# A change to a kernel

A Trainium2 kernel in raw Bass. Each change is traced through the code before it is run; then its result is given, and at the end why.

## The inputs

From the reference program:

~~~python
D_MODEL = 2048
BATCH = 1
SEQ = 256
DEPTH = 1
DEC_BATCH = 8
DEC_SEQ = 4
PAST_LEN = 2048
PAGE_SIZE = 128
A_HEADS = 8
A_DK = 128
A_DV = 128
A_KEY_WIDTH = A_HEADS * A_DK
A_WIDTH = A_HEADS * A_DV
HGRN_CHUNK = 64
B_HEADS = 16
B_KV_HEADS = 4
B_GROUP = B_HEADS // B_KV_HEADS
B_HD = 64
B_WIDTH = B_HEADS * B_HD
B_KV_WIDTH = B_KV_HEADS * B_HD
WINDOW = 128
ATTN_SCALE = 1.0 / math.sqrt(B_HD)
NEG_LOGIT = -1e30
LB_FLOOR = 1e-20
N_BUCKETS = 32
MAX_DISTANCE = 128
MIX_WIDTH = A_WIDTH + B_WIDTH
SPLIT_POINTS = (A_KEY_WIDTH,
                2 * A_KEY_WIDTH,
                2 * A_KEY_WIDTH + A_WIDTH,
                2 * A_KEY_WIDTH + 2 * A_WIDTH,
                2 * A_KEY_WIDTH + 2 * A_WIDTH + B_WIDTH,
                2 * A_KEY_WIDTH + 2 * A_WIDTH + B_WIDTH + B_KV_WIDTH)
IN_WIDTH = 2 * A_KEY_WIDTH + 2 * A_WIDTH + B_WIDTH + 2 * B_KV_WIDTH
D_FF = ((8 * D_MODEL // 3 + 255) // 256) * 256
RMS_EPS = 1e-6
_drawn_inputs = setup_inputs
def setup_inputs(seed: int = 0) -> dict:
    key = jax.random.key(seed)
    ks = jax.random.split(key, 20)
    w = min(WINDOW, PAST_LEN)
    def nrm(k, shape, scale):
        return scale * jax.random.normal(k, shape, jnp.float32)
    return {
        'x_prompt': nrm(ks[0], (BATCH, SEQ, D_MODEL), 1.0),
        'x_sample': nrm(ks[1], (DEC_BATCH, DEC_SEQ, D_MODEL), 1.0),
        'cache_k': nrm(ks[2], (DEPTH, DEC_BATCH, w, B_KV_HEADS, B_HD), 1.0),
        'cache_v': nrm(ks[3], (DEPTH, DEC_BATCH, w, B_KV_HEADS, B_HD), 1.0),
        'state_hgrn': nrm(ks[4], (DEPTH, DEC_BATCH, A_HEADS, A_DK, A_DV), 0.5),
        'norm_mix': 1.0 + nrm(ks[5], (DEPTH, D_MODEL), 0.02),
        'w_in': nrm(ks[6], (DEPTH, D_MODEL, IN_WIDTH), D_MODEL ** -0.5),
        'lower_bounds': 1.0 + nrm(ks[7], (DEPTH, A_KEY_WIDTH), 0.1),
        'hgrn_norm': 1.0 + nrm(ks[8], (DEPTH, A_DV), 0.02),
        'q_norm': 1.0 + nrm(ks[9], (DEPTH, B_HD), 0.02),
        'k_norm': 1.0 + nrm(ks[10], (DEPTH, B_HD), 0.02),
        'attn_sinks': nrm(ks[11], (DEPTH, B_HEADS), 0.5),
        'rel_bias_table': nrm(ks[12], (N_BUCKETS, B_HEADS), 0.5),
        'w_out': nrm(ks[13], (DEPTH, MIX_WIDTH, D_MODEL), MIX_WIDTH ** -0.5),
        'norm_ffn': 1.0 + nrm(ks[14], (DEPTH, D_MODEL), 0.02),
        'w_gate': nrm(ks[15], (DEPTH, D_MODEL, D_FF), D_MODEL ** -0.5),
        'w_up': nrm(ks[16], (DEPTH, D_MODEL, D_FF), D_MODEL ** -0.5),
        'w_down': nrm(ks[17], (DEPTH, D_FF, D_MODEL), D_FF ** -0.5),
    }
def setup_inputs(seed=0):
    import zlib
    import numpy as np
    out = dict(_drawn_inputs(seed))
    spreads = {}
    factors = {'hgrn_norm': 6.212, 'q_norm': 26.227, 'attn_sinks': 82.73, 'norm_ffn': 4.018}
    for name, (base, spread) in spreads.items():
        noise = np.random.default_rng([zlib.crc32(name.encode()), seed]).standard_normal(out[name].shape)
        drawn = base * np.exp(spread * noise) if base else spread * noise
        out[name] = __import__('jax').numpy.asarray(drawn.astype(out[name].dtype))
    for name, factor in factors.items():
        out[name] = (out[name] * factor).astype(out[name].dtype)
    return out
~~~

## The kernel

This version passes the check below. Parts that the changes do not touch are left out, as marked.

~~~python
import math
from contextlib import ExitStack
import numpy as np
import concourse.bass as bass
from concourse import mybir
F32 = mybir.dt.float32
F32R = mybir.dt.float32r
U8 = mybir.dt.uint8
ALU = mybir.AluOpType
ACT = mybir.ActivationFunctionType
AX = mybir.AxisListType
P = 128
# ... lines 13 to 17 left out
T = TP + TS
# ... lines 19 to 45 left out
S_AT = 14
# ... lines 47 to 52 left out
S_HN = 45
# ... lines 54 to 56 left out
KEYS_FIRST = [8, 9, 0, 1, 2, 3, 4, 5, 6, 7]
# ... lines 58 to 86 left out
def layer_kernel(nc, x_prompt, x_sample, cache_k, cache_v, state_hgrn, norm_mix, w_in, lower_bounds, hgrn_norm,
# ... lines 88 to 98 left out
    with ExitStack() as ctx:
        def sb(name, shape, dt=F32):
            return ctx.enter_context(nc.sbuf_tensor(name, shape, dt))
        def sem(name):
            return ctx.enter_context(nc.semaphore(name))
# ... lines 104 to 157 left out
        ms_q = reg_qkf[:, 0:8 * T]
        ms_k = reg_qkf[:, 14 * T:16 * T]
        ms_h = reg_qkf[:, 16 * T:24 * T]
# ... lines 161 to 215 left out
        rt_done = sem("rt_done")
# ... lines 217 to 224 left out
        qk_root = sem("qk_root")
        qk_normed = sem("qk_normed")
# ... lines 227 to 259 left out
        sp_copied = sem("sp_copied")
        so_done = sem("so_done")
        so_copied = sem("so_copied")
        lb_sub = sem("lb_sub")
        lb_exp = sem("lb_exp")
        f_sig = sem("f_sig")
        k_made = sem("k_made")
        q_sig = sem("q_sig")
        q_made = sem("q_made")
        i_copied = sem("i_copied")
        g_sig = sem("g_sig")
        g_made = sem("g_made")
        v_t = sem("v_t")
        v_tokd = sem("v_tokd")
        lv_done = sem("lv_done")
        lv_kept = sem("lv_kept")
        lv_next = sem("lv_next")
        at_zero = sem("at_zero")
        s0_in = [sem(f"s0_in{i}") for i in range(4)]
        kv_t = sem("kv_t")
        kv_copied = sem("kv_copied")
        v_owned = sem("v_owned")
        sm_o = sem("sm_o")
        sm_own = sem("sm_own")
        o_taken = sem("o_taken")
        own_taken = sem("own_taken")
        o_t = sem("o_t")
        sm_oc = sem("sm_oc")
        sm_st = sem("sm_st")
        s0_new = sem("s0_new")
        s0_out = [sem(f"s0_out{i}") for i in range(4)]
        po_done = sem("po_done")
        po_copied = sem("po_copied")
        ktp_done = sem("ktp_done")
        ktp_copied = sem("ktp_copied")
        ps_done = sem("ps_done")
        ps_copied = sem("ps_copied")
        ps_out = sem("ps_out")
# ... lines 298 to 303 stand in the diff
        hl_done = sem("hl_done")
        x_added = sem("x_added")
        sq2_done = sem("sq2_done")
        ssq2_done = sem("ssq2_done")
        xgh_done = sem("xgh_done")
        xgl_done = sem("xgl_done")
        rstd2_done = sem("rstd2_done")
        gate_scaled = sem("gate_scaled")
        gate_silu = sem("gate_silu")
        gate_ready = sem("gate_ready")
        inner_done = sem("inner_done")
        innerh_done = sem("innerh_done")
        innerl_done = sem("innerl_done")
        down_added = sem("down_added")
        yt_done = sem("yt_done")
        yt_copied_a = sem("yt_copied_a")
        yt_copied_v = sem("yt_copied_v")
        y_out = sem("y_out")
        outs = sem("outs")
        n_outs = [0]
        def out_dma(eng, dst, src):
            eng.dma_start(dst, src).then_inc(outs, 16)
            n_outs[0] += 1
        block = ctx.enter_context(nc.Block())
        def units_through(s):
            return s + 1 if s < S_O else U_O + 2 * (s - S_O + 1)
        def units_ffn(c, i, down):
            if down:
                return U_FFN + 8 * (min(c + 2, NCH)) \
                    + 16 * c + 4 * (i + 1)
            if c < 2:
                return U_FFN + 8 * c + i + 1
            return U_FFN + 8 * c + 16 * (c - 1) + i + 1
        def gu_slab(c):
            return S_FFN + 8 * c + 4 * max(c - 1, 0)
        def dn_slab(c):
            return S_FFN + 8 * min(c + 2, NCH) + 4 * c
        def ffn_walk(gate_up, down):
# ... lines 342 to 504 left out
        def _(act):
            seq = [0]
            def link(ins):
                seq[0] += 1
                ins.then_inc(act_seq, 1)
                act.wait_ge(act_seq, seq[0])
# ... lines 511 to 533 left out
            def root(n, rows):
                act.wait_ge(ms_done, n)
                nc.scalar.activation(rows, rows, ACT.Sqrt).then_inc(rt_done, 1)
            def lower_bound():
                act.wait_ge(lb_sub, 1)
                nc.scalar.activation(lbs[:, 2, :], lbs[:, 1, :], ACT.Exp).then_inc(lb_exp, 1)
            def evacuate(s):
                if s < S_F:
                    if s < 10:
                        act.wait_ge(qkv_done, s + 1)
                        if s >= 2:
                            act.wait_ge(qk_ssq, s - 1)
                        src = reg_g[:, s, :] if s < 8 else kvT[:, s - 8, :]
                        nc.scalar.activation(tmp[:, s % 2, :], src, ACT.Square).then_inc(qk_sq, 1)
                elif s < S_Q:
                    h = s - S_F
                    act.wait_ge(z_made, h + 1)
                    nc.scalar.activation(k_a[:, h, :], f_a[:, h, :], ACT.Sigmoid, scale=-1.0)
                    nc.scalar.activation(f_a[:, h, :], f_a[:, h, :], ACT.Sigmoid).then_inc(f_sig, 1)
                elif s < S_I:
                    h = s - S_Q
                    act.wait_ge(z_made, AH + h + 1)
                    if h >= 2:
                        act.wait_ge(q_made, h - 1)
                    nc.scalar.activation(sig[:, h % 2, :], q_a[:, h, :], ACT.Sigmoid).then_inc(q_sig, 1)
                elif s < S_G:
                    h = s - S_I
                    if h == 0:
                        act.wait_ge(so_done, 1)
                    if h >= 2:
                        act.wait_ge(v_t, h - 1)
                    act.wait_ge(is_made, h + 1)
                    nc.scalar.activation(iT[:, h % 2, 0:TP], acc[bank_in(s)][:, 0:TP], ACT.Copy).then_inc(i_copied, 1)
                elif s < S_O:
                    h = s - S_G
                    act.wait_ge(z_made, 2 * AH + h + 1)
                    if h >= 2:
# ... lines 571 to 577 stand in the diff
                        nc.scalar.activation(k_both[HD * half:HD * half + HD, k, :], src, ACT.Copy)\
                            .then_inc(k_copied, 1)
            def token_major():
                act.wait_ge(vk_t, 1)
                nc.scalar.activation(v_tok[:, 0:2, :], mx[:, 0, :].rearrange("p (j c) -> p j c", j=2), ACT.Copy)\
                    .then_inc(vk_tok, 1)
                act.wait_ge(vk_t, 2)
                act.wait_ge(spilled, 16)
                nc.scalar.activation(k_tok[:, 0, :], mx[:, 2, 0:256], ACT.Copy)
                nc.scalar.activation(v_tok[0:TS, 2, :], mx[0:TS, 1, 0:256], ACT.Copy).then_inc(vk_tok, 1)
                nc.scalar.activation(k_tok[0:TS, 1, :], mx[0:TS, 1, 256:512], ACT.Copy).then_inc(vk_tok, 1)
            def exps(n):
                j = n % 2
                cols = slice(0, 2 * WIN) if j else slice(WIN, 2 * WIN)
                act.wait_ge(sc_max, n + 1)
                nc.scalar.activation(st[:, n % 2, 2, :], st[:, n % 2, 2, :], ACT.Exp)
                for h in range(G):
                    sc = scores[:, n % 2, h, cols]
                    ins = nc.scalar.activation(sc, sc, ACT.Exp, bias=st[:, n % 2, 1, h:h + 1],
                                               accum_out=st[:, n % 2, 3, h:h + 1])
                ins.then_inc(sc_exp, 1)
            def probs_copy(n):
                j = n % 2
                act.wait_ge(pt_done, n + 1)
                if n >= 1:
                    act.wait_ge(pv_done, n)
                for blk in range(1 - j, 2):
                    ins = nc.scalar.activation(probs_t[:, blk], mx[:, 2 + blk, :].rearrange("p (h t) -> p h t", h=G),
                                               ACT.Copy)
                ins.then_inc(pt_copied, 1)
            def out_high(n):
                k, j = divmod(n, 2)
                act.wait_ge(pv_done, n + 1)
# ... lines 611 to 616 stand in the diff
                        src = reg_g[HD * (g % 2):HD * (g % 2) + HD, 2 * k + g // 2, TP:T]
                        dst = q_rows[HD * (k % 2):HD * (k % 2) + HD, k, :, LB * g:LB * g + LB]
                        nc.scalar.activation(dst, src.rearrange("p (b l) -> p b l", b=NB), ACT.Copy)\
                            .then_inc(qr_done, 1)
                act.wait_ge(sc_biased, 2 * KVH)
                for n in range(2):
                    nc.scalar.activation(kT_cache[:, n, :, WIN:NK], kvT[:, 0:2, TP:T], ACT.Copy).then_inc(kn_copied, 1)
            def s_exps():
                act.wait_ge(ss_max, 1)
                nc.scalar.activation(s_st[:, 2, :], s_st[:, 2, :], ACT.Exp)
                for b in range(NB):
                    ins = nc.scalar.activation(s_scores[:, b, :], s_scores[:, b, :], ACT.Exp,
                                               bias=s_st[:, 1, b:b + 1], accum_out=s_st[:, 3, b:b + 1])
                ins.then_inc(ss_exp, 1)
            def s_probs_copy(n):
                act.wait_ge(sp_t, n + 1)
                nc.scalar.activation(s_probs_t[:, 4 * n:4 * n + 4, :],
                                     mx[:, 2 * n, :].rearrange("p (b m) -> p b m", b=4), ACT.Copy)
                nc.scalar.activation(s_new_t[:, 4 * n:4 * n + 4, :],
                                     mx[0:TS, 2 * n + 1, :].rearrange("p (b m) -> p b m", b=4), ACT.Copy)\
                    .then_inc(sp_copied, 1)
            def s_out_copy():
                act.wait_ge(so_done, 1)
                src = mx[0:HD, 0, :].rearrange("p (k b m) -> p k b m", k=KVH, b=NB)
                dst = s_out.rearrange("p (k m) (b l) -> p k m b l", k=KVH, b=NB)
                for g in range(G):
                    ins = nc.scalar.activation(dst[HD * (g % 2):HD * (g % 2) + HD, :, g // 2],
                                               src[:, :, :, LB * g:LB * g + LB], ACT.Copy)
                ins.then_inc(so_copied, 1)
                act.wait_ge(so_copied, 1)
                nc.scalar.activation(mix_h[:, :, TP:T], s_out, ACT.Copy).then_inc(so_copied, 1)
            def v_copy(h):
                if h == 0:
                    act.wait_ge(outs, 16 * TOKEN_OUTS)
                act.wait_ge(v_t, h + 1)
                for j in range(2):
                    ins = nc.scalar.activation(v_a[:, j, P * h:P * h + P], sp_bank[0][:, P * j:P * j + P], ACT.Copy,
# ... lines 654 to 674 left out
            def h_squares(heads):
# ... lines 676 to 678 left out
                for h in heads:
# ... lines 680 to 682 left out
            def h_high(heads):
                act.wait_ge(unit_done, S_O)
                for h in heads:
                    act.wait_ge(h_gated, h + 1)
                    nc.scalar.activation(act_h[:, h, :], q_a[:, h, :], ACT.Copy).then_inc(hh_done, 1)
# ... lines 688 to 710 left out
            for s in range(S_FFN):
                if 0 <= s - S_AT < 8:
                    high(s - 1 + WH, units_through(s - 1))
                if 0 <= s - S_AT - 2 < 8:
                    out_high(s - S_AT - 2)
                if 0 <= s - S_AT < 8:
                    exps(s - S_AT)
                    evacuate(s - 1)
                if 0 <= s - S_AT - 1 < 8:
                    probs_copy(s - S_AT - 1)
                if s == S_LB:
                    lower_bound()
                if s == S_QKN - 2:
                    root(2, ms_q)
                if s == S_QKN - 1:
                    root(3, ms_k)
                if s == S_QKN:
                    k_halves()
                if s == S_QKN + 1:
                    token_major()
                if s == S_SA - 1:
                    q_to_rows()
                if s == S_SA + 2:
                    s_exps()
                if s == S_SA + 4:
                    s_probs_copy(0)
                    s_probs_copy(1)
                    s_out_copy()
                if 0 <= s - S_PO < 4:
                    prompt_out_copy(2 * (s - S_PO))
                    prompt_out_copy(2 * (s - S_PO) + 1)
                if 0 <= s - S_VT < AH:
                    v_copy(s - S_VT)
                if s in (S_SM + 4, S_SM + 8):
                    sampled_out_copy((s - S_SM) // 4 - 1)
                if s in (S_SM, S_SM + 4):
                    sampled_keys_copy((s - S_SM) // 4)
                if 0 <= s - S_PS < 4:
                    prompt_state_copies(s - S_PS)
                if s == S_HN:
                    h_squares(range(2, 6))
# ... lines 752 to 759 stand in the diff
                    evacuate(s)
                if s == S_HN - 1:
                    h_squares(range(0, 2))
                if s >= S_FFN - 4:
                    for m in (2 * (s - S_FFN + 4), 2 * (s - S_FFN + 4) + 1):
                        x2_high(m)
                if s < S_FFN - 1:
                    high(s + WH, units_through(s))
            for m in range(8, KD):
                x2_high(m)
            high(S_FFN - 1 + WH, U_FFN)
            root(5, rstd2)
            def gate_up(c):
                for i in range(GU):
                    t, up = divmod(i, 2)
                    n = c * FC + t
                    if not up:
                        act.wait_ge(gate_scaled, n + 1)
                        nc.scalar.activation(tmp[:, 2 + t % 2, :], tmp[:, t % 2, :], ACT.Silu).then_inc(gate_silu, 1)
                    else:
                        act.wait_ge(inner_done, n + 1)
                        nc.scalar.activation(mix_h[:, FC * (c % 2) + t, :], tmp[:, 4 + t % 2, :], ACT.Copy)\
                            .then_inc(innerh_done, 1)
                    ahead(gu_slab(c) + i, units_ffn(c, i, False))
            def ahead(s, units):
                if s + WH >= N_SLABS:
                    return
                high(s + WH, units)
            def down(c):
                for i in range(DN):
                    ahead(dn_slab(c) + i, units_ffn(c, i, True))
            def y_copies(q):
                act.wait_ge(yt_done, q + 1)
                for j in (0, 2):
                    rows = P if j < 2 else TS
                    nc.scalar.activation(xtok[0:rows, j, 512 * q:512 * q + 512], mx[0:rows, j, :], ACT.Copy)\
                        .then_inc(yt_copied_a, 1)
# ... lines 797 to 800 left out
        def _(dve):
            seq = [0]
            def link(ins):
                seq[0] += 1
                ins.then_inc(dve_seq, 1)
                dve.wait_ge(dve_seq, seq[0])
# ... lines 807 to 812 left out
            def mean_square(rows, ps, width, n):
                nc.vector.tensor_scalar(rows, ps, 1.0 / width, EPS, ALU.mult, ALU.add).then_inc(ms_done, 1)
                dve.wait_ge(rt_done, n)
            def norm1():
# ... lines 817 to 838 left out
                link(nc.vector.reciprocal(rs, rs))
# ... lines 840 to 845 left out
            def lower_bound():
                x, d, e, r = (lbs[:, n, :] for n in range(4))
                link(nc.vector.tensor_copy(r, x))
                nc.vector.tensor_tensor(d, x, r, ALU.subtract).then_inc(lb_sub, 1)
                dve.wait_ge(lb_exp, 1)
                link(nc.vector.reciprocal(r, e))
                link(nc.vector.tensor_tensor(e, e, r, ALU.mult))
                link(nc.vector.tensor_tensor(e, e, e, ALU.subtract))
                link(nc.vector.tensor_scalar(x, e, LB_FLOOR, None, ALU.max))
                link(nc.vector.tensor_scalar(d, e, -1.0, 1.0, ALU.mult, ALU.add))
# ... lines 856 to 858 left out
            def bias_of_rows():
                dve.wait_ge(lut_done, 2)
                nc.vector.tensor_copy(s_bias, mx[:, 2, 0:132])
                nc.vector.tensor_copy(head_g[:, 3:4], mx[:, 2, 132:133]).then_inc(lut_copied, 1)
                link(nc.vector.tensor_scalar(head_g[:, 0:1], head_g[:, 0:1], SCALE, None, ALU.mult))
            def evacuate(s):
                ps = acc[bank_in(s)][:, 0:T]
                dve.wait_ge(unit_done, s + 1)
                if S_I <= s < S_G:
                    nc.vector.tensor_tensor(i_s[:, s - S_I, :], ps[:, TP:T], rstd1[:, TP:T], ALU.mult)\
                        .then_inc(is_made, 1)
                    return
                if s < S_F:
                    dst = reg_g[:, s, :] if s < 8 else kvT[:, s - 8, :]
                elif s < S_Q:
                    dst = f_a[:, s - S_F, :]
                elif s < S_I:
                    dst = q_a[:, s - S_Q, :]
                else:
                    dst = reg_g[:, s - S_G, :]
                nc.vector.tensor_tensor(dst, ps, rstd1[:, :], ALU.mult).then_inc(qkv_done if s < S_F else z_made, 1)
            def finish(s):
                if S_F <= s < S_Q:
                    h = s - S_F
                    dve.wait_ge(f_sig, h + 1)
                    nc.vector.tensor_scalar(f_a[:, h, :], f_a[:, h, :], lbs[:, 1, h:h + 1], lbs[:, 0, h:h + 1],
                                            ALU.mult, ALU.add)
                    nc.vector.tensor_scalar(k_a[:, h, :], k_a[:, h, :], lbs[:, 1, h:h + 1], None, ALU.mult)\
                        .then_inc(k_made, 1)
                elif S_Q <= s < S_I:
                    h = s - S_Q
                    dve.wait_ge(q_sig, h + 1)
                    nc.vector.tensor_tensor(q_a[:, h, :], q_a[:, h, :], sig[:, h % 2, :], ALU.mult).then_inc(q_made, 1)
                elif S_G <= s < S_O:
                    h = s - S_G
                    dve.wait_ge(g_sig, h + 1)
                    nc.vector.tensor_tensor(reg_g[:, h, :], reg_g[:, h, :], sig[:, h % 2, :], ALU.mult)\
                        .then_inc(g_made, 1)
            def qk_mean(i):
                dst = ms_q[:, T * i:T * i + T] if i < 8 else ms_k[:, T * (i - 8):T * (i - 7)]
# ... lines 899 to 913 stand in the diff
                k, j = divmod(n, 2)
                cols = slice(0, 2 * WIN) if j else slice(WIN, 2 * WIN)
                width = 2 * WIN if j else WIN
                sc = scores[:, n % 2, :, cols]
                mneg, es = st[:, n % 2, 1, :], st[:, n % 2, 2, :]
                dve.wait_ge(sc_done, n + 1)
                dve.wait_ge(bias_in[k % 2], 64 * (k // 2 + 1))
                if n >= 2:
                    dve.wait_ge(pt_done, n - 1)
                ps = mx[:, 0:2, :].rearrange("p a (b s) -> p (a b) s", b=2)[:, :, 0:width]
                nc.vector.tensor_tensor(sc, ps, bias_buf[k % 2][:, :, cols], ALU.add).then_inc(sc_biased, 1)
                dve.wait_ge(sc_biased, n + 1)
                link(nc.vector.tensor_reduce(st[:, n % 2, 0, :], sc, AX.X, ALU.max))
                if n == 0:
                    dve.wait_ge(sinks_in, 16)
                sk = sinks[:, G * k:G * k + G].rearrange("p (gg par) -> p par gg", par=2)
                mx4 = st[:, n % 2, 0, :].rearrange("p (par gg) -> p par gg", par=2)
                link(nc.vector.tensor_tensor(mx4, mx4, sk, ALU.max))
                nc.vector.tensor_tensor(es.rearrange("p (par gg) -> p par gg", par=2), sk, mx4, ALU.subtract)
                nc.vector.tensor_scalar(mneg, st[:, n % 2, 0, :], -1.0, None, ALU.mult).then_inc(sc_max, 1)
            def softmax_back(n):
                dve.wait_ge(sc_exp, n + 1)
                link(nc.vector.tensor_tensor(st[:, n % 2, 3, :], st[:, n % 2, 3, :], st[:, n % 2, 2, :], ALU.add))
                nc.vector.reciprocal(st[:, n % 2, 4, :], st[:, n % 2, 3, :]).then_inc(sc_inv, 1)
            def out_low(n):
                k, j = divmod(n, 2)
                dve.wait_ge(mixh_done, n + 1)
                nc.vector.tensor_tensor(mix_l[:, 2 * k:2 * k + 2, P * j:P * j + P],
                                        mx[:, 2, 0:256].rearrange("p (m t) -> p m t", m=2),
                                        mix_h[:, 2 * k:2 * k + 2, P * j:P * j + P].bitcast(F32),
                                        ALU.subtract).then_inc(mixl_done, 1)
            def s_bias_place():
                dve.wait_ge(qr_zero, 2)
                for b in range(NB):
                    nc.vector.tensor_copy(s_bias_new[:, b, LB * b:LB * b + LB], s_bias[:, WIN:WIN + LB])\
                        .then_inc(sb_new, 1)
            def keys_copy(i):
# ... lines 951 to 968 left out
            def s_softmax_front():
                dve.wait_ge(ss_biased, 3)
                link(nc.vector.tensor_reduce(s_st[:, 0, :], s_scores, AX.X, ALU.max))
                link(nc.vector.tensor_scalar(s_st[:, 0, :], s_st[:, 0, :], head_g[:, 3:4], None, ALU.max))
# ... lines 973 to 975 left out
            def s_softmax_back():
                dve.wait_ge(ss_exp, 1)
                link(nc.vector.tensor_tensor(s_st[:, 3, :], s_st[:, 3, :], s_st[:, 2, :], ALU.add))
                link(nc.vector.reciprocal(s_st[:, 4, :], s_st[:, 3, :]))
# ... lines 980 to 1010 left out
            def level_up(lv):
# ... lines 1012 to 1027 left out
                link(nc.vector.tensor_tensor(k_l, k_l, fa, ALU.mult))
# ... lines 1029 to 1041 left out
                                        ALU.mult).then_inc(lv_next, 1)
            def sampled_take(u):
                g, p = divmod(u, 4)
                dve.wait_ge(sm_o, u + 1)
                for bb in range(2):
                    ps = sp_bank[1][:, P * bb:P * bb + P]
                    mine = own[:, 2 * p + bb:2 * p + bb + 1]
                    if p == 0 and bb == 0:
                        if g:
                            dve.wait_ge(o_t, g)
                        link(nc.vector.tensor_scalar(o_tok, ps, mine, None, ALU.mult))
                    else:
                        ins = nc.vector.scalar_tensor_tensor(out=o_tok, in0=ps, scalar=mine, in1=o_tok, op0=ALU.mult,
                                                             op1=ALU.add)
                        if bb == 0:
                            link(ins)
                ins.then_inc(o_taken, 1)
                dve.wait_ge(o_taken, u + 1)
                if p == 1:
                    dve.wait_ge(sm_own, g + 1)
                    nc.vector.tensor_tensor(o_tok, sp_bank[3][:, 0:P], o_tok, ALU.add).then_inc(own_taken, 1)
                    dve.wait_ge(own_taken, g + 1)
            def new_states(u):
                g, p = divmod(u, 4)
                dve.wait_ge(s0_in[u % 4], 32 * (u // 4 + 1))
                dve.wait_ge(sm_st, u + 1)
                for hh in range(HG):
                    for bb in range(2):
                        t = TP + LB * (2 * p + bb)
                        s = s0[:, u % 4, hh, bb, :]
                        ins = nc.vector.scalar_tensor_tensor(
                            out=s, in0=s, scalar=f_a[:, HG * g + hh, t:t + 1],
                            in1=sp_bank[hh][:, P * bb:P * bb + P], op0=ALU.mult, op1=ALU.add)
                    ins.then_inc(s0_new, 1)
            def h_mean(heads):
                for h in heads:
                    dve.wait_ge(h_ssq, h + 1)
                    if h == 0:
# ... lines 1080 to 1088 stand in the diff
                    nc.vector.tensor_tensor(q_a[:, h, :], q_a[:, h, :], reg_g[:, h, :], ALU.mult).then_inc(h_gated, 1)
                def lows(h):
                    dve.wait_ge(hh_done, h + 1)
# ... lines 1092 to 1097 stand in the diff
                    gate(h)
                for h in heads:
                    lows(h)
            def add_unit(u):
                m = u % 16
                if u == 0:
                    dve.wait_ge(reloaded, 16)
                if u >= 16:
                    dve.wait_ge(x_added, m + 1)
                dve.wait_ge(unit_done, U_O + u + 1)
                nc.vector.tensor_tensor(xT[:, m, :], acc[(U_O + u) % 4][:, 0:T], xT[:, m, :], ALU.add)\
                    .then_inc(x_added, 1)
            def x2_low(m):
                dve.wait_ge(xgh_done, m + 1)
                nc.vector.scalar_tensor_tensor(out=act_l[:, x2_place(m), :], in0=xT[:, m, :],
                                               scalar=gains[:, 1, m:m + 1],
                                               in1=act_h[:, x2_place(m), :].bitcast(F32),
                                               op0=ALU.mult, op1=ALU.subtract).then_inc(xgl_done, 1)
            norm1()
            for s in range(S_FFN):
                if 0 <= s - S_AT < 8:
                    softmax_front(s - S_AT)
                if 0 <= s - S_AT - 2 < 8:
                    out_low(s - S_AT - 2)
                if 0 <= s - S_AT < 8:
                    evacuate(s - 1)
                    low(s - 1 + WL, units_through(s - 1))
                    softmax_back(s - S_AT)
                    finish(s - 1)
                if s == S_LB:
                    lower_bound()
# ... lines 1129 to 1141 stand in the diff
                    bias_of_rows()
                if s == S_SA - 1:
                    s_bias_place()
                if S_SA <= s <= S_SA + 1:
                    keys_copy(2 * (s - S_SA))
                    keys_copy(2 * (s - S_SA) + 1)
                if s == S_SA + 1:
                    s_bias_add(0)
                if s == S_SA + 2:
                    s_bias_add(1)
                    s_bias_add(2)
                    s_softmax_front()
                    s_softmax_back()
                if s == S_SA + 4:
                    s_out_low()
                if 0 <= s - S_LV < 8:
                    level_merge(s - S_LV)
                if 0 <= s - S_SM - 1 < NU:
                    new_states(s - S_SM - 1)
                    finish(s - 1)
                if 0 <= s - S_LV < 8:
                    next_level(s - S_LV)
                if 0 <= s - S_SM - 1 < NU:
                    low(s - 1 + WL, units_through(s - 1))
                if s == S_LV + 8:
                    cross_copy()
                if 0 <= s - S_SM < NU:
                    sampled_take(s - S_SM)
                if s == S_HN + 1:
# ... lines 1171 to 1180 stand in the diff
                    evacuate(s)
                if S_O <= s:
                    for u in (2 * (s - S_O), 2 * (s - S_O) + 1):
                        add_unit(u)
                if s >= S_FFN - 4:
                    for m in (2 * (s - S_FFN + 4), 2 * (s - S_FFN + 4) + 1):
                        x2_low(m)
                if not (S_SM <= s < S_SM + NU or s == S_FFN - 1):
                    low(s + WL, units_through(s))
                    finish(s)
            for m in range(8, KD):
                x2_low(m)
            low(S_FFN - 1 + WL, U_FFN)
            dve.wait_ge(ssq2_done, 1)
            mean_square(rstd2, mx[:, 0, 0:T], D, 5)
            nc.vector.reciprocal(rstd2, rstd2).then_inc(rstd2_done, 1)
            dve.wait_ge(rstd2_done, 1)
            def gate_up(c):
                for i in range(GU):
                    t, up = divmod(i, 2)
                    n = c * FC + t
                    ps = acc[bank_gu(i)][:, 0:T]
                    dve.wait_ge(unit_done, units_ffn(c, i, False))
                    if not up:
                        if n >= 2:
                            dve.wait_ge(gate_silu, n - 1)
                        nc.vector.tensor_tensor(tmp[:, t % 2, :], ps, rstd2, ALU.mult).then_inc(gate_scaled, 1)
                        dve.wait_ge(gate_silu, n + 1)
                        nc.vector.tensor_tensor(tmp[:, 2 + t % 2, :], tmp[:, 2 + t % 2, :], rstd2, ALU.mult)\
                            .then_inc(gate_ready, 1)
                    else:
                        dve.wait_ge(gate_ready, n + 1)
                        if n >= 2:
                            dve.wait_ge(innerl_done, n - 1)
                        nc.vector.tensor_tensor(tmp[:, 4 + t % 2, :], ps, tmp[:, 2 + t % 2, :], ALU.mult)\
                            .then_inc(inner_done, 1)
                        dve.wait_ge(innerh_done, n + 1)
# ... lines 1218 to 1244 left out
        def _(pe):
# ... lines 1246 to 1282 left out
                for l in range(LB):
                    mm(mx[:, 2, 0:132], rows_of[:, P * l:P * l + P], by_dist[:, 127 - l:127 - l + 132],
                       start=(l == 0), stop=(l == LB - 1))
                for l in range(LB):
                    ins = mm(mx[:, 2, 132:133], rows_of[:, P * l:P * l + P], sink_col,
                             start=(l == 0), stop=(l == LB - 1))
                ins.then_inc(lut_done, 1)
            def passes(bank, s, k, cols, a_hi, a_lo, between, place=lambda i: i):
                w_h = wh[:, s % WH, :].rearrange("p (k c) -> p k c", k=k)
                w_l = wl[:, s % WL, :].rearrange("p (k c) -> p k c", k=k)
                out = acc[bank][:, 0:T]
                for i in range(k):
                    mm(out, w_h[:, i, cols], a_hi[:, place(i), :], start=(i == 0), stop=False)
                    mm(out, w_h[:, i, cols], a_lo[:, place(i), :], start=False, stop=False)
                between()
                for i in range(k):
                    ins = mm(out, w_l[:, i, cols], a_hi[:, place(i), :], start=False, stop=(i == k - 1))
                ins.then_inc(unit_done, 1)
            def passes_as_they_come(bank, s, high_sem, low_sem, between, place=lambda i: i):
                w_h = wh[:, s % WH, :].rearrange("p (k c) -> p k c", k=KD)
                w_l = wl[:, s % WL, :].rearrange("p (k c) -> p k c", k=KD)
                out = acc[bank][:, 0:T]
                for i in range(KD):
                    pe.wait_ge(high_sem, i + 1)
                    mm(out, w_h[:, i, :], act_h[:, place(i), :], start=(i == 0), stop=False)
                between()
                for i in range(KD):
                    mm(out, w_l[:, i, :], act_h[:, place(i), :], start=False, stop=False)
                for i in range(KD):
                    pe.wait_ge(low_sem, i + 1)
                    ins = mm(out, w_h[:, i, :], act_l[:, place(i), :], start=False, stop=(i == KD - 1))
                ins.then_inc(unit_done, 1)
            def qk_squares(i):
                pe.wait_ge(qk_sq, i + 1)
                if i >= 2:
                    pe.wait_ge(qk_kept, i - 1 if i < 9 else 7)
                if i == 9:
                    pe.wait_ge(ms_done, 2)
                mm(mx[:, i % 2, 0:T], pairs, tmp[:, i % 2, :], start=True, stop=True).then_inc(qk_ssq, 1)
            def token_major():
                pe.wait_ge(qkv_done, 12)
                pe.wait_ge(qk_normed, 10)
                for c in range(2):
                    for j in range(2):
                        ins = nc.tensor.transpose(mx[:, 0, 256 * j + P * c:256 * j + P * c + P],
                                                  kvT[:, 2 + c, P * j:P * j + P], ident)
                ins.then_inc(vk_t, 1)
                for c in range(2):
                    nc.tensor.transpose(mx[0:TS, 1, P * c:P * c + P], kvT[:, 2 + c, TP:T], ident)
                    nc.tensor.transpose(mx[0:TS, 1, 256 + P * c:256 + P * c + P], kvT[:, c, TP:T], ident)
                    ins = nc.tensor.transpose(mx[:, 2, P * c:P * c + P], kvT[:, c, P:TP], ident)
                ins.then_inc(vk_t, 1)
            def prompt_scores(n):
# ... lines 1336 to 1346 stand in the diff
                    ins = mm(mx[:, par, 256 * gg:256 * gg + width], reg_g[half, 2 * k + gg, P * j:P * j + P],
                             k_both[half, k, 0:width], start=True, stop=True)
                ins.then_inc(sc_done, 1)
            def probs_transpose(n):
                j = n % 2
                pe.wait_ge(sc_probs, n + 1)
                if n:
                    if n % 2:
                        pe.wait_ge(mixl_done, n)
                    pe.wait_ge(pt_copied, n)
                else:
                    pe.wait_ge(vk_tok, 3)
                for blk in range(1 - j, 2):
                    for h in range(G):
                        ins = nc.tensor.transpose(mx[:, 2 + blk, P * h:P * h + P],
                                                  scores[:, n % 2, h, P * blk:P * blk + P], ident)
                ins.then_inc(pt_done, 1)
            def prompt_out(n):
                k, j = divmod(n, 2)
                pe.wait_ge(pt_copied, n + 1)
                if n:
                    pe.wait_ge(mixl_done, n)
                for g in range(G):
                    par, gg = g % 2, g // 2
                    for blk in range(1 - j, 2):
                        ins = mm(mx[HD * par:HD * par + HD, 2, P * gg:P * gg + P],
                                 v_tok[:, j - 1 + blk, HD * k:HD * k + HD],
                                 probs_t[:, blk, 2 * par + gg, :], start=(blk == 1 - j), stop=(blk == 1))
                ins.then_inc(pv_done, 1)
            def sampled_scores(i):
                if i == 0:
                    pe.wait_ge(pt_copied, 2 * KVH)
                    pe.wait_ge(mixl_done, 2 * KVH)
                    pe.wait_ge(qr_done, 16)
                    pe.wait_ge(kn_copied, 2)
                else:
                    pe.wait_ge(kc_copied, i)
# ... lines 1384 to 1535 left out
            def h_squares(heads):
                pe.wait_ge(po_copied, AH)
                for h in heads:
# ... lines 1539 to 1547 left out
            def at_start(s):
# ... lines 1549 to 1554 left out
                if 0 <= s - S_AT < 8:
                    prompt_scores(s - S_AT)
                if 0 <= s - S_AT - 2 < 8:
                    prompt_out(s - S_AT - 2)
# ... lines 1559 to 1573 left out
                if s in (S_HN, S_HN + 1):
                    h_squares(range(4 * (s - S_HN), 4 * (s - S_HN) + 2))
            def in_the_middle(s):
# ... lines 1577 to 1580 left out
                if 0 <= s - S_AT - 1 < 8:
                    probs_transpose(s - S_AT - 1)
# ... lines 1583 to 1596 left out
                if s in (S_HN, S_HN + 1):
                    h_squares(range(4 * (s - S_HN) + 2, 4 * (s - S_HN) + 4))
# ... lines 1599 to 1618 left out
            for s in range(S_FFN):
                at_start(s)
                pe.wait_ge(high_done, s + 1)
                def low_parts(first):
                    if first:
# ... lines 1624 to 1647 left out
            def gate_up(c):
                for i in range(GU):
# ... lines 1650 to 1662 left out
                    first = c == 0 and i == 0
                    def between():
                        if first:
                            x2_ssq()
                        pe.wait_ge(low_done, s + 1)
                    if first:
# ... lines 1669 to 1723 left out
def kernel(**inputs):
# ... lines 1725 to 1734 left out
    for name, a in zip(("small", "masks", "bucket", "rows"), constants()):
        arrays[f"const_{name}_dram"] = a
        args.append(nc.dram_tensor(f"const_{name}_dram", a.shape, _mybir.dt.from_np(a.dtype), kind="ExternalInput").ap())
    for i, shape in enumerate(_OUTS):
# ... lines 1739 to 1742 left out
~~~

## The check

Each version is built for the chip and then run in the instruction-level simulator with its race detector on. The run must end, and the outputs must be finite and agree with the reference within bounds. A version can fail by a data race, a semaphore race, a deadlock, NaN or inf, wrong values, a read of memory that it has not written, or a refusal by the build. The simulator fills memory that was never written with NaN and refuses most reads of bytes that still belong to an earlier tile.

## Change 1, to the kernel above

~~~diff
--- before.py
+++ after.py
@@ -298,6 +298,7 @@
         h_sq = sem("h_sq")
         h_ssq = sem("h_ssq")
         h_kept = sem("h_kept")
+        h_inv = sem("h_inv")
         h_normed = sem("h_normed")
         h_gated = sem("h_gated")
         hh_done = sem("hh_done")
@@ -571,7 +572,7 @@
                         act.wait_ge(g_made, h - 1)
                     nc.scalar.activation(sig[:, h % 2, :], reg_g[:, h, :], ACT.Sigmoid).then_inc(g_sig, 1)
             def k_halves():
-                act.wait_ge(qk_normed, 10)
+                act.wait_ge(qk_normed, 4)
                 for k in range(KVH):
                     src = kvT[HD * (k % 2):HD * (k % 2) + HD, k // 2, :]
                     for half in range(2):
@@ -611,6 +612,7 @@
                 nc.scalar.activation(mix_h[:, 2 * k:2 * k + 2, P * j:P * j + P],
                                      mx[:, 2, 0:256].rearrange("p (m t) -> p m t", m=2), ACT.Copy).then_inc(mixh_done, 1)
             def q_to_rows():
+                act.wait_ge(qk_normed, 10)
                 act.wait_ge(qr_zero, 2)
                 for k in range(KVH):
                     for g in range(G):
@@ -752,8 +754,8 @@
                 if s == S_HN + 1:
                     h_squares(range(6, 8))
                     root(4, ms_h)
-                if s in (S_HN + 2, S_HN + 3):
-                    h_high(range(4 * (s - S_HN - 2), 4 * (s - S_HN - 1)))
+                if S_HN + 2 <= s < S_HN + 6:
+                    h_high(range(2 * (s - S_HN - 2), 2 * (s - S_HN - 1)))
                 if S_AT <= s + 1 < S_AT + 8:
                     continue
                 if s < S_O:
@@ -899,15 +901,15 @@
                 dve.wait_ge(qk_ssq, i + 1)
                 nc.vector.tensor_scalar(dst, mx[:, i % 2, 0:T], 1.0 / HD, EPS, ALU.mult, ALU.add)\
                     .then_inc(ms_done if i in (7, 9) else qk_kept, 1)
-            def qk_inverse(n, ms):
-                dve.wait_ge(rt_done, n)
-                nc.vector.reciprocal(ms, ms).then_inc(qk_root, 1)
-                dve.wait_ge(qk_root, n - 1)
-            def qk_norm(tiles):
-                for i in tiles:
+            def qk_norm(first, tiles):
+                invs = [ms_q[:, T * i:T * i + T] if i < 8 else ms_k[:, T * (i - 8):T * (i - 7)] for i in tiles]
+                dve.wait_ge(rt_done, 3 if tiles[0] >= 8 else 2)
+                for inv in invs:
+                    nc.vector.reciprocal(inv, inv).then_inc(qk_root, 1)
+                for n, (i, inv) in enumerate(zip(tiles, invs)):
+                    dve.wait_ge(qk_root, first + n + 1)
                     dst = reg_g[:, i, :] if i < 8 else kvT[:, i - 8, :]
                     g = head_g[:, 0:1] if i < 8 else head_g[:, 1:2]
-                    inv = ms_q[:, T * i:T * i + T] if i < 8 else ms_k[:, T * (i - 8):T * (i - 7)]
                     nc.vector.scalar_tensor_tensor(out=dst, in0=dst, scalar=g, in1=inv, op0=ALU.mult, op1=ALU.mult)\
                         .then_inc(qk_normed, 1)
             def softmax_front(n):
@@ -1080,9 +1082,10 @@
                         dve.wait_ge(ps_done, AH // 2)
                     nc.vector.tensor_scalar(ms_h[:, T * h:T * h + T], mx[:, h % 4, 0:T], 1.0 / P, EPS, ALU.mult,
                                             ALU.add).then_inc(ms_done if h == AH - 1 else h_kept, 1)
-            def h_inverse():
+            def h_inverse(heads):
                 dve.wait_ge(rt_done, 4)
-                link(nc.vector.reciprocal(ms_h, ms_h))
+                for h in heads:
+                    nc.vector.reciprocal(ms_h[:, T * h:T * h + T], ms_h[:, T * h:T * h + T]).then_inc(h_inv, 1)
             def h_out(heads):
                 def gate(h):
                     dve.wait_ge(h_normed, h + 1)
@@ -1092,6 +1095,7 @@
                     nc.vector.tensor_tensor(act_l[:, h, :], q_a[:, h, :], act_h[:, h, :].bitcast(F32),
                                             ALU.subtract).then_inc(hl_done, 1)
                 for h in heads:
+                    dve.wait_ge(h_inv, h + 1)
                     nc.vector.scalar_tensor_tensor(out=q_a[:, h, :], in0=q_a[:, h, :], scalar=head_g[:, 2:3],
                                                    in1=ms_h[:, T * h:T * h + T], op0=ALU.mult, op1=ALU.mult)\
                         .then_inc(h_normed, 1)
@@ -1129,13 +1133,11 @@
                 if 3 <= s <= 11:
                     qk_mean(s - 3)
                 if s == S_QKN - 1:
-                    qk_inverse(2, ms_q)
-                    qk_norm(range(0, 4))
-                    qk_mean(9)
+                    qk_norm(0, (0, 1))
                 if s == S_QKN:
-                    qk_inverse(3, ms_k)
-                    qk_norm(KEYS_FIRST[:2])
-                    qk_norm(range(4, 8))
+                    qk_norm(2, (8, 9))
+                if s in (S_AT - 1, S_AT + 1, S_AT + 3):
+                    qk_norm(s - S_AT + 5, (s - S_AT + 3, s - S_AT + 4))
                 if s == S_LUT:
                     bias_by_distance()
                 if s == S_LUT + 1:
@@ -1171,10 +1173,9 @@
                     h_mean(range(4, AH))
                 if s == S_HN:
                     h_mean(range(4))
-                if s == S_HN + 2:
-                    h_inverse()
-                if s in (S_HN + 2, S_HN + 3):
-                    h_out(range(4 * (s - S_HN - 2), 4 * (s - S_HN - 1)))
+                if S_HN + 2 <= s < S_HN + 6:
+                    h_inverse(range(2 * (s - S_HN - 2), 2 * (s - S_HN - 1)))
+                    h_out(range(2 * (s - S_HN - 2), 2 * (s - S_HN - 1)))
                 if S_AT <= s + 1 < S_AT + 8:
                     continue
                 if s < S_O:
@@ -1336,11 +1337,11 @@
                 k, j = divmod(n, 2)
                 width = 2 * WIN if j else WIN
                 if n == 0:
-                    pe.wait_ge(qk_normed, 10)
                     pe.wait_ge(k_copied, 8)
                     pe.wait_ge(vk_tok, 3)
                 else:
                     pe.wait_ge(sc_biased, n)
+                pe.wait_ge(qk_normed, 4 + 2 * k)
                 for g in range(G):
                     par, gg = g % 2, g // 2
                     half = slice(HD * par, HD * par + HD)
~~~

### Trace

1. The hunks, in order.
   - New semaphore `h_inv`.
   - ACT `k_halves`: the wait on `qk_normed` goes from 10 to 4. It reads kvT and writes k_both.
   - ACT `q_to_rows`: gains a wait for `qk_normed` 10.
   - ACT `h_high`: four calls of two heads replace two calls of four.
   - DVE: `qk_inverse` is folded into `qk_norm(first, tiles)`, with one reciprocal per tile in ms_q or ms_k, counted on `qk_root`.
   - DVE: `h_inverse(heads)` does one head at a time and counts `h_inv`. `h_out` waits for `h_inv` h + 1.
   - DVE main loop: the old block at S_QKN - 1 (`qk_inverse`, `qk_norm(range(0, 4))`, `qk_mean(9)`) and the old block at S_QKN are replaced by five calls of two tiles.
   - DVE main loop: the head output is spread over S_HN + 2 to S_HN + 5.
   - PE `prompt_scores`: waits for `qk_normed` 4 + 2k instead of 10 at n = 0.

2. `h_inv`: is it counted correctly? Calls are heads (0, 1), (2, 3), (4, 5), (6, 7) at s = 47 to 50. After the first call the count reaches 2 and `h_out` waits for 1, then 2. The last call reaches 8 and waits for 7, then 8. The wait `dve.wait_ge(h_inv, h + 1)` stands between each reciprocal and the read of its ms_h slice. Two unwaited reciprocals touch disjoint slices of T columns. This closes.

3. `h_high` against `h_out`: ACT waits `h_gated` h + 1. DVE gates both heads of a pair before it runs `lows`, which waits `hh_done` h + 1. ACT issues the same pair at the same s. The heads come in ascending order on both sides, so the counts match.

4. `qk_norm` by hand.
   - S_QKN - 1: first = 0, tiles (0, 1), wait `rt_done` 2. The two reciprocals bring `qk_root` to 2, the norms wait for 1 and 2, and `qk_normed` becomes 2.
   - S_QKN: first = 2, tiles (8, 9), wait `rt_done` 3. `qk_root` goes to 4 and `qk_normed` to 4.
   - s = 13 (S_AT - 1): first = 4, tiles (2, 3), `qk_normed` 6.
   - s = 15: first = 6, tiles (4, 5), `qk_normed` 8.
   - s = 17: first = 8, tiles (6, 7), `qk_normed` 10.

   All ten tiles appear once, and each norm has a wait on its own reciprocal. The `qk_root` arithmetic is sound.

5. Keys in `k_halves`: does 4 cover tiles 8 and 9? The fourth increment is tile 9's, on one in-order DVE queue, so kvT[:, 0:2] is normalised by then. `prompt_scores(n)` with k = n // 2 reads reg_g tiles 2k and 2k + 1. For k = 0 it waits 4 (tiles 0, 1 done); for k = 1 it waits 6 (2, 3); for k = 3 it waits 10 (6, 7). As dependencies on data these are right.

6. Who now makes the mean for tile 9? The surviving caller is `if 3 <= s <= 11: qk_mean(s - 3)`, which gives i = 0 at s = 3, i = 4 at s = 7 and i = 8 at s = 11. The removed block held `qk_mean(9)`, and none of the new lines holds it. The DVE loop is printed in full between the listing and the diff, and no other call stands there.

7. What hung on `qk_mean(9)`: its `tensor_scalar` incremented `ms_done`, by `.then_inc(ms_done if i in (7, 9) else qk_kept, 1)`. The counts of the earlier code are the first norm 1, tile 7 to 2, tile 9 to 3, head 7 to 4 (used by `root(4, ms_h)`), and the second norm to 5 (`mean_square(rstd2, ..., 5)`). The body of `norm1` is partly left out, but the numbers 2 to 5 at the printed roots fix its share at one. With the call gone, `ms_done` stops at 2 after tile 7.

8. Does anything wait for 3? ACT at s = S_QKN - 1 runs `root(3, ms_k)`, whose first line is `act.wait_ge(ms_done, n)` with n = 3. Only then would it give `rt_done` its third increment. DVE at s = S_QKN enters `qk_norm(2, (8, 9))` and does `dve.wait_ge(rt_done, 3)`. The only later DVE increment of `ms_done` is in `h_mean`, at s = 46, behind that wait on the same queue. ACT waits for DVE and DVE waits for ACT: a cycle, independent of timing.

9. Is PE able to break it? `qk_squares(9)` waits `ms_done` 2 and `qk_kept` 7, both met, and only increments `qk_ssq`. It never touches `ms_done`. The cycle stands.

10. A separate question: with all ten norms no longer finished by S_QKN, who else waits for 10? PE `token_major` keeps `pe.wait_ge(qk_normed, 10)` before its first transpose. Its `vk_t` feeds ACT's `vk_tok`, and `prompt_scores(0)` waits for `vk_tok` 3. DVE at s = 14 begins with `softmax_front(0)`, whose `dve.wait_ge(sc_done, 1)` needs `prompt_scores(0)`. At that point `qk_normed` would be 6; the values 8 and 10 come at s = 15 and 17, behind that wait. So even with step 8 set aside, PE waits for 10, DVE waits for scores, and neither moves.

11. `q_to_rows`: `qk_normed` 10 is waited for before reading reg_g tiles 0 to 7 in columns TP:T, so the queries would be final. This placement is late enough by its data. The longer life of ms_q against f_a, k_a or other views of its region rests on lines left out and is not judged.

12. Weighing: two certain cycles were found. The first met is at S_QKN - 1 and S_QKN, where `ms_done` can never reach 3; the second is `token_major` waiting for ten norms of which four follow `sc_done`. Nothing earlier in the changed code gives a certain race or bad value. The forecast is that the run stops with engines waiting on each other.

Verdict before the run: it deadlocks (chance of passing: 2 in 100).

### Result

The version deadlocked.

~~~text
DeadlockException: Deadlock detected!
simulate(): machine quiescent with 31 timeline(s) still parked — deadlock:
  core 0 I-2152: parked on SemWait { wait: SyncWait { sync_type: semaphore, id: 135, ant_name: Some("rt_done"), wait_mode: sem_ge_imm, wait_value: Some(3), wait_reg: None }, receive_overhead_ns: 7 }
  core 0 I-495: parked on SemWait { wait: SyncWait { sync_type: semaphore, id: 158, ant_name: Some("sc_exp"), wait_mode: sem_ge_imm, wait_value: Some(1), wait_reg: None }, receive_overhead_ns: 8 }
  core 0 I-5279: parked on SemWait { wait: SyncWait { sync_type: semaphore, id: 145, ant_name: Some("qk_normed"), wait_mode: sem_ge_imm, wait_value: Some(10), wait_reg: None }, receive_overhead_ns: 29 }
[cut]
~~~

## Trying a fix

Steps 6 to 8 found this: I-2152, parked on `rt_done` 3, lacks the lost `qk_mean(9)`. I-5279, parked on `qk_normed` 10, is step 10's `token_major`. The message is cut. Restore the mean after the first norms; lower `token_major` to 4, since its key tiles are final then.

~~~diff
--- before.py
+++ after.py
@@ -1135,4 +1135,5 @@
                 if s == S_QKN - 1:
                     qk_norm(0, (0, 1))
+                    qk_mean(9)
                 if s == S_QKN:
                     qk_norm(2, (8, 9))
@@ -1323,5 +1324,5 @@
             def token_major():
                 pe.wait_ge(qkv_done, 12)
-                pe.wait_ge(qk_normed, 10)
+                pe.wait_ge(qk_normed, 4)
                 for c in range(2):
                     for j in range(2):
~~~

`ms_done` reaches 3 again, so `root(3, ms_k)` can run and `qk_normed` reaches 4 before the first scores. `token_major` may then write `mx` early, but the fourth norm follows both last means on the DVE queue. The later score waits 6, 8 and 10 are met at s = 13, 15 and 17. The remaining risk is a left-out wait for ten norms, or a left-out view over `ms_q`, whose life is now longer. Chance of passing: 84 in 100.

The patched version passed the check.

The run confirms the two edits together; neither was tested alone, and the patched version was not run on a chip. The patch cures both cycles and keeps the spread norms. It takes back none of the split calls. The try states that I-5279 "is step 10's `token_major`"; that is only likely, since the message names no engine and left-out lines could wait too. The pass meets the forecast's doubt about `ms_q` in the simulator only.

## Why change 1 failed

The rule, from the code, is that a wait needs enough increments that are not held, directly or through another engine, behind that wait. Before the change, `qk_mean(9)` stood at `S_QKN - 1`, ahead of the DVE wait for the root of `ms_k`, and all ten norms were issued before `softmax_front(0)`. The change drops that call, so `ms_done` stays at 2, ACT stays in `root(3, ms_k)`, and DVE waits for the third `rt_done` ahead of every later increment of `ms_done`. The hang page of the Trainium skill names unsatisfiable semaphore waits as a cause of hangs, so a chip would hang too (not run).

The trace in hindsight. The forecast was right. Steps 6 to 8 decided it. Step 8 is false in "The only later DVE increment of `ms_done` is in `h_mean`": `mean_square(rstd2, mx[:, 0, 0:T], D, 5)` increments it too, also behind the wait, so the cycle holds. Step 7's share of one for `norm1` is inferred from the printed roots, since part of `norm1` is left out. Step 10's second cycle follows from the printed lines, but no run showed it alone: the first cycle would also park the wait for ten norms.

To carry over. When a block of calls is split and rescheduled, list every call the old block held and find its new place, then recheck each remaining wait for the old total against increments that now come later on a queue.
